# A change to a kernel

A Trainium2 kernel in raw Bass. Each change is traced through the code before it is run; then its result is given, and at the end why.

## The inputs

From the reference program:

~~~python
D_MODEL = 1024
BATCH = 1
SEQ = 256
DEPTH = 1
DA_HEADS = 4
DA_HD = 64
DA_WIDTH = DA_HEADS * 2 * DA_HD
ML_HEADS = 4
ML_HD = 128
ML_WIDTH = ML_HEADS * ML_HD
CONV_W = 4
CHUNK = 64
Q_BLOCK = 128
N_GROUPS = 4
EXPERTS_PER_GROUP = 8
TOP_K = 2
D_EXPERT = 256
EPS = 1e-6
IN_SIZES = (DA_WIDTH, DA_WIDTH, DA_WIDTH,
            2 * ML_WIDTH, ML_WIDTH, ML_WIDTH,
            2 * ML_HEADS,
            D_MODEL, D_MODEL)
N_IN = sum(IN_SIZES)
kernel_name = 'hybrid_diffattn_mlstm_hmoe_adaln'
_drawn_inputs = setup_inputs
def setup_inputs(seed: int = 0) -> dict:
    key = jax.random.key(seed)
    ks = jax.random.split(key, 32)
    L, D, G, E, F = DEPTH, D_MODEL, N_GROUPS, EXPERTS_PER_GROUP, D_EXPERT
    nrm = lambda k, shape, s: jax.random.normal(k, shape, jnp.float32) * s
    f_bias = jnp.broadcast_to(jnp.linspace(3.0, 6.0, ML_HEADS, dtype=jnp.float32), (L, ML_HEADS))
    b_if = jnp.concatenate([nrm(ks[5], (L, ML_HEADS), 0.1),
                            f_bias + nrm(ks[6], (L, ML_HEADS), 0.1)], axis=-1)
    return {
        'x': nrm(ks[0], (BATCH, SEQ, D), 1.0),
        'c': nrm(ks[1], (BATCH, D), 1.0),
        'w_ada': nrm(ks[2], (L, D, 6 * D), 0.5 * D ** -0.5),
        'b_ada': nrm(ks[3], (L, 6 * D), 0.01),
        'norm1': 1.0 + nrm(ks[4], (L, D), 0.02),
        'w_in': nrm(ks[7], (L, D, N_IN), D ** -0.5),
        'b_if': b_if,
        'conv_w': nrm(ks[8], (L, CONV_W, 2 * ML_WIDTH), CONV_W ** -0.5),
        'conv_b': nrm(ks[9], (L, 2 * ML_WIDTH), 0.01),
        'lam_q1': nrm(ks[10], (L, DA_HD), 0.1),
        'lam_k1': nrm(ks[11], (L, DA_HD), 0.1),
        'lam_q2': nrm(ks[12], (L, DA_HD), 0.1),
        'lam_k2': nrm(ks[13], (L, DA_HD), 0.1),
        'diff_norm': 1.0 + nrm(ks[14], (L, 2 * DA_HD), 0.02),
        'mlstm_norm': 1.0 + nrm(ks[15], (L, ML_HD), 0.02),
        'w_br_a': nrm(ks[16], (L, DA_WIDTH, D), DA_WIDTH ** -0.5),
        'w_br_m': nrm(ks[17], (L, ML_WIDTH, D), ML_WIDTH ** -0.5),
        'w_out': nrm(ks[18], (L, D, D), D ** -0.5),
        'norm2': 1.0 + nrm(ks[19], (L, D), 0.02),
        'w_rg': nrm(ks[20], (L, D, G), D ** -0.5),
        'b_rg': nrm(ks[21], (L, G), 0.01),
        'w_re': nrm(ks[22], (L, D, G * E), D ** -0.5),
        'b_re': nrm(ks[23], (L, G * E), 0.01),
        'w_e1': nrm(ks[24], (L, G, E, D, F), D ** -0.5),
        'w_e3': nrm(ks[25], (L, G, E, D, F), D ** -0.5),
        'w_e2': nrm(ks[26], (L, G, E, F, D), F ** -0.5),
        'norm_f': 1.0 + nrm(ks[27], (D,), 0.02),
    }
def setup_inputs(seed=0):
    import zlib
    import numpy as np
    out = dict(_drawn_inputs(seed))
    spreads = {}
    factors = {'b_ada': 4.398,
     'norm1': 6.064,
     'conv_b': 64.0,
     'lam_q1': 8.0,
     'lam_q2': 4.417,
     'diff_norm': 8.0,
     'mlstm_norm': 8.0,
     'norm2': 4.487,
     'b_rg': 8.0,
     'b_re': 8.0,
     'norm_f': 9.676}
    for name, (base, spread) in spreads.items():
        noise = np.random.default_rng([zlib.crc32(name.encode()), seed]).standard_normal(out[name].shape)
        drawn = base * np.exp(spread * noise) if base else spread * noise
        out[name] = __import__('jax').numpy.asarray(drawn.astype(out[name].dtype))
    for name, factor in factors.items():
        out[name] = (out[name] * factor).astype(out[name].dtype)
    return out
~~~

## The kernel

This version passes the check below. Parts that the changes do not touch are left out, as marked.

~~~python
from contextlib import ExitStack
import numpy as np
import concourse.bass as bass
from concourse import mybir
F32 = mybir.dt.float32
I32 = mybir.dt.int32
U32 = mybir.dt.uint32
ALU = mybir.AluOpType
ACT = mybir.ActivationFunctionType
AX = mybir.AxisListType
P = 128
D, T = 1024, 256
KD, TT = D // P, T // P
HEADS, DA_HD = 4, 64
EPS = 1e-6
G, E, F = 4, 8, 256
NE = G * E
QUAD = 4
NQ = NE // QUAD
CAP = P // QUAD
# ... lines 21 to 31 left out
def unit_list():
# ... lines 33 to 37 left out
    units += [("ada", 4096 + 256 * i) for i in range(4)]
    units += [("out", 256 * i) for i in range(4)]
# ... lines 40 to 73 stand in the diff
    out = np.zeros((P, NCONST), np.float32)
    def put(name, value):
        c0, shape = CONSTS[name]
        out[:, c0:c0 + int(np.prod(shape))] = np.broadcast_to(value, (P,) + shape).reshape(P, -1)
# ... lines 78 to 83 left out
    ali = np.where(dist >= 0, -slopes[:, None, None] * dist, NEG).transpose(1, 0, 2)
    put("alibi", np.concatenate([ali[:, :, P:], ali], axis=2))
    tri = np.where(i[None, :] >= i[:, None], 0.0, NEG)
# ... lines 87 to 96 stand in the diff
        def sb(name, shape, dt=F32):
            return ctx.enter_context(nc.sbuf_tensor(name, [P] + list(shape), dt))
# ... lines 99 to 103 left out
        xn = sb("xn", [TT, D])
        hT = sb("hT", [KD, T])
# ... lines 106 to 115 left out
        tmp = sb("tmp", [2, 512])
# ... lines 117 to 120 left out
        b_r = sb("b_r", [G + NE])
        w_r = sb("w_r", [KD, G + NE])
# ... lines 123 to 132 left out
        gt1b = att[:, 0:1024]
        gt2b = att[:, 1024:2048]
        nfb = att[:, 2048:3072]
# ... lines 136 to 142 stand in the diff
        pgate = spare[:, 256:512].rearrange("p (t e n) -> p t e n", t=TT, e=QUAD)
        ptg = spare[:, 512:1024].rearrange("p (b t n) -> p b t n", b=2, t=TT)
        grow = o[:].rearrange("p a (b n) -> p (a b) n", b=2)
# ... lines 146 to 148 left out
        junk = hT[:].rearrange("p a n -> p (a n)")
        def K(name):
            c0, shape = CONSTS[name]
            ap = const[:, c0:c0 + int(np.prod(shape))]
            if len(shape) == 2:
                return ap.rearrange("p (a b) -> p a b", a=shape[0])
            if len(shape) == 3:
                return ap.rearrange("p (a b c) -> p a b c", a=shape[0], b=shape[1])
            return ap
        ident, ones = K("ident"), K("ones")
        def col(name, i=0, n=1):
            r0 = ROWS[name][0]
            return cols[:, r0 + i:r0 + i + n]
        small_at, small = [0], {}
        def S(name, n=1):
            if name not in small:
                small[name] = (small_at[0], n)
                small_at[0] += n
            a, n = small[name]
            return sm[:, a:a + n]
        r_at, r_names = [0], {}
        def R(name, *shape):
            if name not in r_names:
                r_names[name] = (r_at[0], shape)
                r_at[0] += int(np.prod(shape))
            a, shape = r_names[name]
            ap = router[:, a:a + int(np.prod(shape))]
            if len(shape) == 2:
                return ap.rearrange("p (a b) -> p a b", a=shape[0])
            if len(shape) == 3:
                return ap.rearrange("p (a b c) -> p a b c", a=shape[0], b=shape[1])
            return ap
# ... lines 181 to 183 left out
        def pb(job):
            return bank[JOB[job] % 8]
        def full(job):
            return bank_full[JOB[job] % 8], JOB[job] // 8 + 1
        def free(job):
            return bank_free[JOB[job] % 8], JOB[job] // 8 + 1
        def filled(ins, job):
            ins.then_inc(bank_full[JOB[job] % 8], 1)
        def release(ins, job):
            ins.then_inc(bank_free[JOB[job] % 8], 1)
        x_in, const_in, const2_in, c_in, vec_in, bc_in, nf_in, gt1_in, gt2_in, wr_in, out_done = (
            sem(n) for n in ("x_in", "const_in", "const2_in", "c_in", "vec_in", "bc_in", "nf_in", "gt1_in", "gt2_in", "wr_in", "out_done"))
        landed = [sem(f"landed{i}") for i in range(RING)]
        used = sem("used")
# ... lines 198 to 204 stand in the diff
        s = {n: sem(n) for n in names}
        w_ada = t["w_ada"][0].rearrange("(k p) n -> p k n", p=P)
# ... lines 207 to 217 left out
        def _(sp):
# ... lines 219 to 224 left out
            for n, (kind, c0) in enumerate(UNITS):
                if n >= RING:
                    sp.wait_ge(*full(UNIT_JOB[n - RING]))
# ... lines 228 to 237 left out
            def load_quad(q, it):
                for u in range(QU):
                    sp.wait_ge(used, it * QU + (u - QU + 1))
# ... lines 241 to 257 left out
        def _(pool):
# ... lines 259 to 261 left out
        def _(act):
            chain = [0]
            def link(ins):
                chain[0] += 1
                ins.then_inc(act_chain, 1)
                act.wait_ge(act_chain, chain[0])
# ... lines 268 to 284 left out
            for tt in range(TT):
                act.activation(junk[:, tt * D:(tt + 1) * D], x[:, tt, :], ACT.Square,
                               accum_out=S("ms1", TT)[:, tt:tt + 1]).then_inc(s["sq"], 1)
# ... lines 288 to 308 left out
            for h in range(HEADS):
                for c in range(2):
                    act.wait_ge(s["smax"], 2 * h + c + 1)
                    act.activation(sc[:, h % 2, c, 0:P], sc[:, h % 2, c, 0:P], ACT.Exp,
                                   bias=S(f"nmx{h % 2}", 4)[:, 2 * c:2 * c + 1],
                                   accum_out=S(f"Z{h % 2}", 4)[:, 2 * c:2 * c + 1])
                    act.activation(sc[:, h % 2, c, P:384], sc[:, h % 2, c, P:384], ACT.Exp,
                                   bias=S(f"nmx{h % 2}", 4)[:, 2 * c + 1:2 * c + 2],
                                   accum_out=S(f"Z{h % 2}", 4)[:, 2 * c + 1:2 * c + 2]).then_inc(s["pexp"], 1)
# ... lines 318 to 323 left out
            for h in range(HEADS):
# ... lines 325 to 329 left out
                act.activation(wts[h][:, T:384], wts[h][:, T:384], ACT.Exp,
                               bias=S("ccol", 16)[:, 4 + h:5 + h]).then_inc(s["wexp"], 1)
# ... lines 332 to 341 left out
            for i in range(4):
                act.wait_ge(s["conv_out"], i + 1)
                pair = mqk[:, 2 * i:2 * i + 2, :].rearrange("p a n -> p (a n)")
# ... lines 345 to 351 left out
            for tt in range(TT):
                act.wait_ge(*full(f"o{tt}"))
                for h in range(HEADS):
                    ins = act.activation(o[:, tt, h * P:(h + 1) * P], pb(f"o{tt}")[:, h * P:(h + 1) * P], ACT.Square,
                                         accum_out=S("ms2", 8)[:, tt * 4 + h:tt * 4 + h + 1])
# ... lines 357 to 359 left out
            for i in range(4):
                act.wait_ge(*full(f"ga{i}"))
                release(act.activation(ga[:, 2 * i:2 * i + 2, :], pb(f"ga{i}")[:].rearrange("p (a n) -> p a n", a=2),
                                       ACT.Sigmoid), f"ga{i}")
            for h in range(HEADS):
                act.wait_ge(*free(f"num{h}"))
                for tt in range(TT):
                    ins = act.activation(tmp[:, 0, (2 * h + tt) % 4 * P:((2 * h + tt) % 4 + 1) * P],
                                         osig[:, tt, h * P:(h + 1) * P], ACT.Square,
                                         accum_out=S("ms3", 8)[:, tt * 4 + h:tt * 4 + h + 1])
# ... lines 370 to 375 left out
            for i in range(2):
                act.wait_ge(*full(f"yaT{i}"))
                release(act.activation(yT[:, 2 * i:2 * i + 2, :], pb(f"yaT{i}")[:].rearrange("p (a n) -> p a n", a=2),
                                       ACT.Identity, scale=S("dgain", 1), bias=0.0), f"yaT{i}")
            act.wait_ge(*full("num2"))
            act.wait_ge(*full("num3"))
            act.dma_start(gt2b, t["b_ada"][0, 5 * D:6 * D].partition_broadcast(P)).then_inc(gt2_in, 16)
            act.dma_start(nfb, t["norm_f"].partition_broadcast(P)).then_inc(nf_in, 16)
            for i in range(4):
                act.wait_ge(*full(f"gm{i}"))
                release(act.activation(gm2[:, 2 * i:2 * i + 2, :], pb(f"gm{i}")[:].rearrange("p (a n) -> p a n", a=2),
                                       ACT.Sigmoid), f"gm{i}")
            for i in range(2):
# ... lines 389 to 408 stand in the diff
                               bias=R("ngmax", TT)[:, tt:tt + 1],
                               accum_out=R("gsum", TT)[:, tt:tt + 1]).then_inc(s["rexp"], 1)
            act.wait_ge(s["lg_r"], 2)
            act.activation(R("e2", TT), R("dv", TT), ACT.Exp).then_inc(s["rexp"], 1)
            act.memzero(outs2[:, 0:512]).then_inc(s["o_act"], 1)
            def gather_half(b, half, count):
                act.wait_ge(s["g_full"], count)
                for j in range(4):
                    k = 4 * half + j
                    ins = act.activation(xg[:, b, k, :], bank[4][:, j * P:(j + 1) * P], ACT.Identity,
                                         bias=S("B2", KD)[:, k:k + 1], scale=S("A2", KD)[:, k:k + 1])
                ins.then_inc(s["g_evac"], 1)
            def quad(it, b):
                act.wait_ge(used, it * QU + UP_UNITS)
# ... lines 423 to 425 left out
                act.wait_ge(used, it * QU + QU)
                act.wait_ge(s["scat"], it + 1)
                act.activation(outs2[:, 0:512], bank[6][:], ACT.Copy).then_inc(s["o_act"], 1)
# ... lines 429 to 440 left out
            act.activation(S("one_k", 1), ones[:, 0:1], ACT.Copy).then_inc(s["act_end"], 1)
            for tt in range(TT):
                act.wait_ge(s["x3"], 2 * tt + 2)
                act.activation(junk[:, tt * D:(tt + 1) * D], x[:, tt, :], ACT.Square,
                               accum_out=S("ms5", TT)[:, tt:tt + 1]).then_inc(s["sq5"], 1)
# ... lines 446 to 448 left out
        def _(dve):
            chain = [0]
            def link(ins):
                chain[0] += 1
                ins.then_inc(dve_chain, 1)
                dve.wait_ge(dve_chain, chain[0])
# ... lines 455 to 460 stand in the diff
            link(dve.reciprocal(S("r1", TT), S("std1", TT)))
            for tt in range(TT):
                dve.tensor_scalar(xn[:, tt, :], x[:, tt, :], S("r1", TT)[:, tt:tt + 1], None,
                                  ALU.mult).then_inc(s["xn_r"], 1)
            dve.wait_ge(*full("vT"))
# ... lines 466 to 490 stand in the diff
            dve.wait_ge(s["mod1"], 2)
            for i in range(2, 4):
                dve.wait_ge(*full(f"xT{i}"))
# ... lines 494 to 498 left out
            dve.wait_ge(s["lexp"], 1)
            link(dve.tensor_tensor(S("nlam", 1), S("lexp", 2)[:, 1:2], S("lexp", 2)[:, 0:1], ALU.subtract))
            link(dve.tensor_scalar(S("nlam2", 1), S("nlam", 1), -LAMBDA_INIT, None, ALU.add))
            dve.wait_ge(*full("if"))
# ... lines 503 to 505 left out
            dve.wait_ge(*full("ifT"))
            release(dve.tensor_copy(grow[0:4, 0:2, :], pb("ifT")[0:4, :].rearrange("p (a n) -> p a n", a=2)), "ifT")
            dve.wait_ge(*free("ifT"))
# ... lines 509 to 511 left out
            for i in range(2):
                dve.wait_ge(*full(f"v{i}"))
                release(dve.tensor_copy(v[:, :, 256 * i:256 * i + 256],
                                        pb(f"v{i}")[:].rearrange("p (t n) -> p t n", t=2)), f"v{i}")
            dve.wait_ge(*free("v1"))
# ... lines 517 to 595 left out
            def decay(h):
                dve.wait_ge(s["wexp"], h + 1)
                job = f"ms{h}"
                dve.wait_ge(*full(job))
                release(dve.scalar_tensor_tensor(out=wts[h], in0=pb(job)[:, 0:384], scalar=P ** -0.5,
                                                 in1=wts[h], op0=ALU.mult, op1=ALU.mult), job)
            def hidden(h):
                job = f"num{h}"
                dve.wait_ge(*full(job))
# ... lines 605 to 625 left out
            dve.tensor_scalar(S("var3", 8), S("ms3", 8), 1.0 / P, EPS, ALU.mult, ALU.add).then_inc(s["var3"], 1)
            dve.wait_ge(s["std3"], 1)
            link(dve.reciprocal(S("r3", 8), S("std3", 8)))
            for tt in range(TT):
# ... lines 630 to 644 stand in the diff
                dve.wait_ge(*full(job))
                release(dve.tensor_tensor(view, pb(job)[:].rearrange("p (a n) -> p a n", a=2), view, ALU.mult), job)
            for i in range(4):
                job, view, va = f"brm{i}", gm2[:, 2 * i:2 * i + 2, :], ga[:, 2 * i:2 * i + 2, :]
                dve.wait_ge(*free(f"gm{i}"))
                dve.wait_ge(*full(job))
# ... lines 651 to 701 stand in the diff
            link(dve.tensor_copy(gi, idx[:, 0]))
            ohg = R("ohg", TT, G)
            iota8 = K("iota8")
            link(dve.tensor_tensor(ohg, iota8[:, :, 0:G], gi[:, :, 0:1].to_broadcast([P, TT, G]), ALU.is_equal))
            prod = R("prod", TT, G, E)
            e_lg = lg[:, :, G:G + NE].rearrange("p t (g e) -> p t g e", g=G)
            link(dve.tensor_tensor(prod, e_lg, ohg.unsqueeze(3).to_broadcast([P, TT, G, E]), ALU.mult))
            link(dve.tensor_reduce(esel, prod.rearrange("p t g e -> p t e g"), AX.X, ALU.add))
            for tt in range(TT):
                link(dve.max(e_top[:, tt, :], esel[:, tt, :]))
            own(dve.tensor_tensor(R("dv", TT).unsqueeze(2), e_top[:, :, 1:2], e_top[:, :, 0:1], ALU.subtract), "lg_r", 2)
            for tt in range(TT):
                link(dve.max_index(idx[:, 1, tt, :], e_top[:, tt, :], esel[:, tt, :]))
            link(dve.tensor_copy(ei, idx[:, 1]))
            oh1, oh2 = R("oh1", TT, E), R("oh2", TT, E)
# ... lines 717 to 728 left out
            w1, w2 = R("w1", TT), R("w2", TT)
# ... lines 730 to 735 left out
            NX = NE + QUAD
            gate, rank = R("gate", TT, NX), R("rank", TT, NX)
            link(dve.tensor_tensor(R("g32", TT, NE).rearrange("p t (g e) -> p t g e", g=G),
                                   ohg.unsqueeze(3).to_broadcast([P, TT, G, E]),
                                   we.unsqueeze(2).to_broadcast([P, TT, G, E]), ALU.mult))
            link(dve.tensor_copy(gate[:, :, 0:NE], R("g32", TT, NE)))
            link(dve.tensor_copy(gate[:, :, NE:NX], gate[:, :, 0:QUAD]))
            dve.wait_ge(*full("rank"))
            link(dve.scalar_tensor_tensor(out=rank[:, :, 0:NE], in0=pb("rank")[:, 0:2 * NE].rearrange("p (t n) -> p t n", t=2),
                                          scalar=1.0, in1=mask, op0=ALU.add, op1=ALU.mult))
            release(dve.reduce_max(S("cmax", 1)[0:1, :], pb("rank")[0:1, 2 * NE:3 * NE], AX.X), "rank")
            dve.wait_ge(*free("rank"))
# ... lines 748 to 753 stand in the diff
            MC = 2
            def one_hot(at, base, c0):
                dve.tensor_tensor(pone[:], K("slot"), rank[:, :, at].unsqueeze(3).to_broadcast([P, TT, QUAD, CAP]),
                                  ALU.is_equal).then_inc(s["moe_chain"], 1)
# ... lines 758 to 760 left out
            def quad(q, it, b):
                dve.wait_ge(s["pt_full"], it + 1)
                one_hot(bass.ds(q * QUAD + QUAD, QUAD), it * MC, 2)
                dve.wait_ge(s["sig_r"], it + 1)
                dve.tensor_tensor(act_a, bank[5][:, 0:F], sig, ALU.mult).then_inc(s["moe_chain"], 1)
                dve.wait_ge(s["moe_chain"], it * MC + 3)
                dve.tensor_tensor(hid, bank[5][:, F:2 * F], act_a, ALU.mult).then_inc(s["hid_done"], 1)
                dve.wait_ge(s["pt_full"], it + 2)
                dve.tensor_copy(hidT.rearrange("p f n -> p (f n)"), bank[4][:, T:2 * T]).then_inc(s["hT_evac"], 1)
                dve.wait_ge(s["scat"], it + 1)
                dve.tensor_copy(ptg[:, 1 - b].rearrange("p t n -> p (t n)"), bank[4][:, 0:T]).then_inc(s["pt_evac"], 1)
                dve.wait_ge(used, it * QU + QU)
# ... lines 773 to 775 left out
            dve.tensor_copy(ptg[:, 0].rearrange("p t n -> p (t n)"), bank[4][:, 0:T]).then_inc(s["pt_evac"], 1)
# ... lines 777 to 781 left out
            with dve.If(over > 0):
                with dve.Fori(1, PASSES) as p:
                    dve.tensor_scalar(rank, rank, -float(CAP), None, ALU.add).then_inc(s["r_chain"], 1)
# ... lines 785 to 791 left out
            for tt in range(TT):
                for c in range(2):
                    n = 2 * tt + c
                    sl = slice(512 * c, 512 * c + 512)
# ... lines 796 to 798 left out
            dve.tensor_scalar(S("var5", TT), S("ms5", TT), 1.0 / D, EPS, ALU.mult, ALU.add).then_inc(s["var5"], 1)
# ... lines 800 to 806 left out
        def _(pe):
            at = [0]
            def take(job):
                n = JOB[job]
                if n >= 8:
                    pe.wait_ge(bank_free[n % 8], n // 8)
                return bank[n % 8]
            def next_unit(k):
                n = at[0]
                at[0] += 1
                pe.wait_ge(landed[n % RING], 16 * (n // RING + 1))
# ... lines 818 to 829 stand in the diff
                    for k in range(nk):
                        ins = pe.matmul(ps[:, j * T:(j + 1) * T], w[:, k, (j0 + j) * P:(j0 + j + 1) * P], src(k),
                                        start=(k == 0), stop=(k == nk - 1))
                filled(ins, job)
            def proj(job, src, w):
# ... lines 835 to 839 left out
                filled(ins, job)
            hsrc = lambda k: hT[:, k, :]
# ... lines 842 to 847 stand in the diff
            for i in range(4):
                ps = take(f"xT{i}")
                for j in range(2):
                    for tt in range(TT):
# ... lines 852 to 860 stand in the diff
            pe.wait_ge(bc_in, 96)
            ps = take("if")
# ... lines 863 to 867 left out
            for i in range(4):
                if i == 1:
                    ps = take("ifT")
                    pe.wait_ge(*free("if"))
# ... lines 872 to 879 left out
            for i in range(4):
                pe.wait_ge(*free(f"qk{i}"))
# ... lines 882 to 893 left out
            for j, row in enumerate((2, 0)):
                for tt in range(TT):
                    ins = pe.transpose(ps[:, 8 * j + 4 * tt:8 * j + 4 * tt + 4], grow[0:4, row, tt * P:(tt + 1) * P],
                                       ident[0:4, 0:4])
            filled(ins, "cols")
# ... lines 899 to 905 stand in the diff
                proj(f"mv{i}", hsrc, next_unit(8))
            po = [take("o0"), take("o1")]
            pe.wait_ge(*free("v0"))
            pe.wait_ge(*free("v1"))
# ... lines 910 to 915 left out
            def times_v(h):
                pe.wait_ge(*free(f"aT{h}"))
# ... lines 918 to 966 left out
            for i in range(2):
                ps = take(f"yaT{i}")
                pe.wait_ge(*free("o0"))
                pe.wait_ge(*free("o1"))
# ... lines 971 to 977 left out
            for i in range(2):
                ps = take(f"ymT{i}")
                pe.wait_ge(s["hn_r"], 2)
                for j in range(2):
                    for tt in range(TT):
                        h = 2 * i + j
# ... lines 984 to 991 stand in the diff
                for u in range(2):
# ... lines 993 to 1022 stand in the diff
            tri = K("tri")
            pe.matmul(ps[:, 0:NE], tri, m[:, 0, :], start=True, stop=True)
# ... lines 1025 to 1054 left out
                ins.then_inc(s["pt_full"], 1)
            def arrived(w, e, it):
# ... lines 1057 to 1077 stand in the diff
                            if c == 1 and f == 1:
                                ins.then_inc(used, 1)
# ... lines 1080 to 1087 stand in the diff
                pe.wait_ge(s["o_act"], it + 1)
                pe.wait_ge(s["o_dve"], it + 1)
                scatter(1 - b, False, False).then_inc(s["scat"], 1)
                pe.wait_ge(s["g_evac"], it * 2 + 3)
                gather(1)
                pe.wait_ge(s["g_evac"], it * 2 + 4)
# ... lines 1094 to 1102 stand in the diff
            pe.wait_ge(s["g_evac"], 2)
            turn(False)
# ... lines 1105 to 1135 left out
~~~

## The check

Each version is built for the chip and then run in the instruction-level simulator with its race detector on. The run must end, and the outputs must be finite and agree with the reference within bounds. A version can fail by a data race, a semaphore race, a deadlock, NaN or inf, wrong values, a read of memory that it has not written, or a refusal by the build. The simulator fills memory that was never written with NaN and refuses most reads of bytes that still belong to an earlier tile.

## Change 1, to the kernel above

~~~diff
--- before.py
+++ after.py
@@ -40,34 +40,32 @@
     units += [("ada", 5120 + 256 * i) for i in range(4)]
     return units
 def unit_jobs():
-    jobs = [f"ada{i // 2}" for i in range(8)]
+    jobs = ["ada0"] * 4 + ["ada1"] * 4
     jobs += [f"qk{i}" for i in range(4)] + ["v0", "v1"] + [f"ml{i}" for i in range(4)]
     jobs += ["mv0", "mv1", "mo0", "mo1"] + [f"ga{i}" for i in range(4)] + [f"gm{i}" for i in range(4)]
-    jobs += [f"ada{4 + i // 2}" for i in range(8)] + ["bra1", "bra3", "brm1", "brm3"]
-    jobs += [f"ada{8 + i // 2}" for i in range(4)] + [f"wo{i}" for i in range(4)]
-    return jobs + [f"ada{10 + i // 2}" for i in range(4)]
+    jobs += ["ada2"] * 4 + ["ada3"] * 4 + ["bra1", "bra3", "brm1", "brm3"]
+    return jobs + ["ada4"] * 4 + [f"wo{i}" for i in range(4)] + ["ada5"] * 4
 UNITS = unit_list()
 NPRE = len(UNITS)
-QUAD_UNITS = [("w1", 0), ("w1", 1), ("w3", 0), ("w3", 1), ("w1", 2), ("w1", 3), ("w3", 2), ("w3", 3),
-              ("w2", 0), ("w2", 1), ("w2", 2), ("w2", 3)]
+QUAD_UNITS = [(w, e) for w in ("w1", "w3", "w2") for e in range(QUAD)]
 UP_UNITS = 8
 QU = len(QUAD_UNITS)
 QUAD_POS = {u: i for i, u in enumerate(QUAD_UNITS)}
-JOBS = (["cT", "vT"] + [f"xT{i}" for i in range(4)] + [f"ada{i}" for i in range(4)] + ["if"]
+JOBS = (["cT", "ada0", "ada1", "vT"] + [f"xT{i}" for i in range(4)] + ["adaT0", "adaT1", "if"]
         + ["qk0", "ifT", "qk1", "qk2", "qk3"]
         + ["v0", "v1"] + [f"s{i}" for i in range(8)] + [f"ml{i}" for i in range(4)]
         + ["cols", "Mb0", "Mb1", "mv0", "mv1", "o0", "o1", "aT0", "aT1", "mo0", "aT2", "aT3", "mo1"]
         + ["ga0", "ga1", "ms0", "ms1", "ga2", "num0", "ms2", "num1", "ms3", "ga3", "num2", "num3"]
         + ["yaT0", "yaT1"] + [f"gm{i}" for i in range(4)]
-        + ["ymT0", "ymT1"] + [f"ada{i}" for i in range(4, 8)]
+        + ["ymT0", "ymT1", "ada2", "ada3", "gt1b0", "gt1b1", "adaT3"]
         + [f"bra{i}" for i in range(4)] + [f"brm{i}" for i in range(4)]
-        + ["ada8", "ada9"] + [f"wo{i}" for i in range(4)] + ["ada10", "ada11"]
-        + [f"x2T{i}" for i in range(4)] + ["lg", "rank"])
+        + ["ada4", "wo0", "adaT4", "wo1", "rb", "wo2", "x2T0", "wo3", "x2T1", "ada5", "x2T2", "x2T3", "lg",
+           "gt2b0", "gt2b1", "rank"])
 UNIT_JOB = unit_jobs()
 JOB = {n: i for i, n in enumerate(JOBS)}
 CONSTS, NCONST = {}, 0
 for _name, _shape in (("ident", (P,)), ("ones", (P,)), ("tri", (P,)), ("alibi", (HEADS, 384)), ("mask", (384,)),
-                      ("slot", (TT, QUAD, CAP)), ("iota8", (TT, 8)), ("sel", (HEADS, P))):
+                      ("slot", (TT, QUAD, CAP)), ("iota8", (TT, 8))):
     CONSTS[_name] = (NCONST, _shape)
     NCONST += int(np.prod(_shape))
 def constants():
@@ -87,10 +85,6 @@
     put("mask", np.concatenate([tri, np.zeros((P, P)), tri], axis=1))
     put("slot", np.arange(CAP)[None, None, None, :])
     put("iota8", np.arange(8)[None, None, :])
-    sel = np.zeros((P, HEADS, P))
-    for h in range(HEADS):
-        sel[h, h] = 1.0
-    put("sel", sel)
     return out
 def build(nc, t, out):
     with ExitStack() as ctx:
@@ -136,7 +130,8 @@
         yT = qkT
         sig, act_a, hid = tmp[:, 0, 0:F], tmp[:, 0, F:2 * F], tmp[:, 1, 0:F]
         hidT = WT[:].rearrange("p b n -> p (b n)")[:, 0:2 * P].rearrange("p (f n) -> p f n", f=2)
-        scratch = sb("scratch", [P])
+        arow = sb("arow", [2, 256])
+        rbias = sb("rbias", [G + NE])
         lamv = tmp[:, 0, 0:4 * DA_HD].rearrange("p (a n) -> p a n", a=4)
         spare = const[:, CONSTS["alibi"][0]:CONSTS["alibi"][0] + 1024]
         pone = spare[:, 0:256].rearrange("p (t e n) -> p t e n", t=TT, e=QUAD)
@@ -198,7 +193,7 @@
         dve_chain, act_chain = sem("dve_chain"), sem("act_chain")
         names = ["sq", "var", "std", "xn_r", "cols_r", "mod1", "gates", "gexp", "gln", "grows", "conv_out", "mqk_r",
                  "smax", "pexp", "a_r", "emn", "warg", "wexp", "pv", "h_sq", "var2", "std2", "hn_r", "var3", "std3",
-                 "mod2", "merged", "lexp", "lam_e", "x2", "sq2", "var4", "std4", "x2n", "lg_r",
+                 "arow_r", "mod2", "wr_r", "merged", "lexp", "lam_e", "x2", "sq2", "var4", "std4", "x2n", "xT_r", "lg_r",
                  "rexp", "mask_r", "flag_r", "pads", "x3", "sq5", "var5", "std5", "y_out",
                  "g_full", "g_evac", "pg_ready", "pt_full", "pt_evac", "sig_r", "hid_done", "hT_evac",
                  "o_act", "o_dve", "scat", "act_end", "dve_end", "moe_chain", "y_full", "r_chain"]
@@ -389,20 +384,20 @@
                 act.wait_ge(*full(f"ymT{i}"))
                 release(act.activation(yT[:, 4 + 2 * i:6 + 2 * i, :], pb(f"ymT{i}")[:].rearrange("p (a n) -> p a n", a=2),
                                        ACT.Identity, scale=col("mlstm_norm"), bias=0.0), f"ymT{i}")
-            act.wait_ge(s["x2"], 4)
-            for tt in range(TT):
-                act.activation(junk[:, tt * D:(tt + 1) * D], x[:, tt, :], ACT.Square,
-                               accum_out=S("ms4", TT)[:, tt:tt + 1]).then_inc(s["sq2"], 1)
+            for i in range(4):
+                act.wait_ge(s["x2"], i + 1)
+                for tt in range(TT):
+                    ins = act.activation(tmp[:, 1, 0:256], x[:, tt, 256 * i:256 * i + 256], ACT.Square,
+                                         accum_out=S("ms4", 8)[:, 2 * i + tt:2 * i + tt + 1])
+                    if i < 3 or tt == 0:
+                        link(ins)
+                if i == 3:
+                    ins.then_inc(s["sq2"], 1)
+                act.wait_ge(*full(f"x2T{i}"))
+                release(act.activation(hT[:, 2 * i:2 * i + 2, :], pb(f"x2T{i}")[:].rearrange("p (a n) -> p a n", a=2),
+                                       ACT.Copy), f"x2T{i}")
             act.wait_ge(s["var4"], 1)
             act.activation(S("std4", TT), S("var4", TT), ACT.Sqrt).then_inc(s["std4"], 1)
-            act.wait_ge(s["sq2"], 2)
-            for i in range(2):
-                act.wait_ge(*full(f"x2T{i}"))
-                for j in range(2):
-                    k = 2 * i + j
-                    ins = act.activation(hT[:, k, :], pb(f"x2T{i}")[:, j * T:(j + 1) * T], ACT.Identity,
-                                         bias=S("B2", KD)[:, k:k + 1], scale=S("A2", KD)[:, k:k + 1])
-                release(ins, f"x2T{i}")
             act.wait_ge(s["lg_r"], 1)
             for tt in range(TT):
                 act.activation(R("gexp", TT, G)[:, tt, :], R("lg", TT, 36)[:, tt, 0:G], ACT.Exp,
@@ -455,6 +450,24 @@
             def own(ins, name, n):
                 ins.then_inc(s[name], 1)
                 dve.wait_ge(s[name], n)
+            def rows(i):
+                dve.wait_ge(*full(f"ada{i}"))
+                if i >= 2:
+                    last = {2: "adaT0", 3: "adaT1", 4: "gt1b1", 5: "adaT3"}[i]
+                    dve.wait_ge(*full(last))
+                release(dve.tensor_copy(arow[:, i % 2, :], pb(f"ada{i}")[:, 0:256]), f"ada{i}")
+            def columns(dst, i):
+                dve.wait_ge(*full(f"adaT{i}"))
+                turned = pb(f"adaT{i}")[:, 0:256].rearrange("p (j u r) -> p u j r", j=2, u=4)[:, :, :, 0]
+                release(dve.tensor_tensor(dst.rearrange("p (u j) -> p u j", u=4), turned,
+                                          col("b_ada", 8 * i, 8).rearrange("p (u j) -> p u j", u=4), ALU.add),
+                        f"adaT{i}")
+                dve.wait_ge(*free(f"adaT{i}"))
+            def spread(dst, g):
+                for i in range(2):
+                    job, sl = f"gt{g}b{i}", slice(512 * i, 512 * i + 512)
+                    dve.wait_ge(*full(job))
+                    release(dve.tensor_tensor(dst[:, sl], pb(job)[:], dst[:, sl], ALU.add), job)
             dve.wait_ge(s["sq"], 2)
             dve.tensor_scalar(S("var1", TT), S("ms1", TT), 1.0 / D, EPS, ALU.mult, ALU.add).then_inc(s["var"], 1)
             dve.wait_ge(s["std"], 1)
@@ -466,25 +479,16 @@
             release(dve.tensor_copy(cols[:], pb("vT")[:, 0:NROWS]), "vT")
             dve.wait_ge(*free("vT"))
             dve.tensor_scalar(S("dgain", 1), col("diff_norm"), 1.0 - LAMBDA_INIT, None, ALU.mult).then_inc(s["cols_r"], 1)
+            rows(0)
+            rows(1)
             dve.wait_ge(bc_in, 96)
             for i in range(2):
                 ins = dve.tensor_tensor_reduce(lamv[:, 2 * i, :], lamv[:, 2 * i, :], lamv[:, 2 * i + 1, :], 1.0, 0.0,
                                                ALU.mult, ALU.add, S("ldot", 2)[:, i:i + 1])
             ins.then_inc(s["lam_e"], 1)
-            def columns(dst, job, i0):
-                dve.wait_ge(*full(job))
-                for j in range(4):
-                    ins = dve.tensor_tensor_reduce(scratch[:], pb(job)[:, j * P:(j + 1) * P], ident, 1.0, 0.0,
-                                                   ALU.mult, ALU.add, dst[:, i0 + j:i0 + j + 1])
-                    if j == 3:
-                        release(ins, job)
-                        dve.wait_ge(*free(job))
-                    else:
-                        link(ins)
             m1 = S("m1", 16)
-            for i in range(4):
-                columns(m1, f"ada{i}", 4 * i)
-            link(dve.tensor_tensor(m1, m1, col("b_ada", 0, 16), ALU.add))
+            columns(m1[:, 0:8], 0)
+            columns(m1[:, 8:16], 1)
             dve.tensor_copy(S("B1", KD), m1[:, 0:8]).then_inc(s["mod1"], 1)
             dve.scalar_tensor_tensor(out=S("A1", KD), in0=m1[:, 8:16], scalar=1.0, in1=col("norm1", 0, 8),
                                      op0=ALU.add, op1=ALU.mult).then_inc(s["mod1"], 1)
@@ -630,15 +634,13 @@
                 view = osig[:, tt, :].rearrange("p (h n) -> p h n", h=4)
                 dve.tensor_tensor(view, view, S("r3", 8)[:, 4 * tt:4 * tt + 4].unsqueeze(2).to_broadcast([P, 4, P]),
                                   ALU.mult).then_inc(s["hn_r"], 1)
+            rows(2)
+            rows(3)
             dve.wait_ge(gt1_in, 16)
-            for i in range(2):
-                job, sl = f"ada{4 + i}", slice(512 * i, 512 * i + 512)
-                dve.wait_ge(*full(job))
-                release(dve.tensor_tensor(gt1b[:, sl], pb(job)[:], gt1b[:, sl], ALU.add), job)
-            B2 = S("B2", KD)
-            for i in range(2):
-                columns(B2, f"ada{6 + i}", 4 * i)
-            dve.tensor_tensor(B2, B2, col("b_ada", 24, 8), ALU.add).then_inc(s["mod2"], 1)
+            spread(gt1b, 1)
+            B2, A2 = S("B2", KD), S("A2", KD)
+            columns(B2, 3)
+            dve.tensor_copy(S("B2_r", KD), B2).then_inc(s["mod2"], 1)
             for i in range(4):
                 job, view = f"bra{i}", ga[:, 2 * i:2 * i + 2, :]
                 dve.wait_ge(*free(f"ga{i}"))
@@ -651,51 +653,50 @@
                 release(dve.tensor_tensor(view, pb(job)[:].rearrange("p (a n) -> p a n", a=2), view, ALU.mult), job)
                 dve.wait_ge(*free(job))
                 dve.tensor_tensor(va, va, view, ALU.add).then_inc(s["merged"], 1)
-            A2 = S("A2", KD)
-            for i in range(2):
-                columns(A2, f"ada{8 + i}", 4 * i)
-            link(dve.tensor_tensor(A2, A2, col("b_ada", 32, 8), ALU.add))
-            own(dve.scalar_tensor_tensor(out=A2, in0=A2, scalar=1.0, in1=col("norm2", 0, 8),
-                                         op0=ALU.add, op1=ALU.mult), "mod2", 2)
-            for i in range(4):
+            def residual(i):
                 dve.wait_ge(*full(f"wo{i}"))
+                if i >= 1:
+                    dve.wait_ge(s["x2"], i)
                 g = gt1b[:, 256 * i:256 * i + 256].unsqueeze(1).to_broadcast([P, TT, 256])
                 tv = tmp[:, 0, :].rearrange("p (t n) -> p t n", t=2)
                 release(dve.tensor_tensor(tv, pb(f"wo{i}")[:].rearrange("p (t n) -> p t n", t=2), g, ALU.mult), f"wo{i}")
                 dve.wait_ge(*free(f"wo{i}"))
                 xv = x[:, :, 256 * i:256 * i + 256]
                 own(dve.tensor_tensor(xv, xv, tv, ALU.add), "x2", i + 1)
-            dve.wait_ge(gt2_in, 16)
-            for i in range(2):
-                job, sl = f"ada{10 + i}", slice(512 * i, 512 * i + 512)
-                dve.wait_ge(*full(job))
-                release(dve.tensor_tensor(gt2b[:, sl], pb(job)[:], gt2b[:, sl], ALU.add), job)
-            dve.wait_ge(s["sq2"], 2)
-            dve.tensor_scalar(S("var4", TT), S("ms4", TT), 1.0 / D, EPS, ALU.mult, ALU.add).then_inc(s["var4"], 1)
+            rows(4)
+            residual(0)
+            columns(A2, 4)
+            own(dve.scalar_tensor_tensor(out=A2, in0=A2, scalar=1.0, in1=col("norm2", 0, 8),
+                                         op0=ALU.add, op1=ALU.mult), "mod2", 2)
+            residual(1)
+            dve.wait_ge(wr_in, 64)
+            dve.wait_ge(*full("rb"))
+            release(dve.tensor_tensor(rbias[:], pb("rb")[:, 0:G + NE], b_r[:], ALU.add), "rb")
+            dve.wait_ge(*free("rb"))
+            for k in range(KD):
+                dve.tensor_scalar(w_r[:, k, :], w_r[:, k, :], A2[:, k:k + 1], None, ALU.mult).then_inc(s["wr_r"], 1)
+            residual(2)
+            residual(3)
+            dve.wait_ge(s["sq2"], 1)
+            link(dve.tensor_reduce(S("ms4s", TT), S("ms4", 8).rearrange("p (i t) -> p t i", t=TT), AX.X, ALU.add))
+            dve.tensor_scalar(S("var4", TT), S("ms4s", TT), 1.0 / D, EPS, ALU.mult, ALU.add).then_inc(s["var4"], 1)
             dve.wait_ge(s["std4"], 1)
             link(dve.reciprocal(S("r4", TT), S("std4", TT)))
+            lg, g8 = R("lg", TT, 36), R("g8", TT, 8)
+            link(dve.memset(g8, -3.0e38))
+            dve.wait_ge(*full("lg"))
+            release(dve.tensor_tensor(lg, pb("lg")[:, 0:72].rearrange("p (t n) -> p t n", t=2),
+                                      S("r4", TT).unsqueeze(2).to_broadcast([P, TT, 36]), ALU.mult), "lg")
+            dve.wait_ge(*free("lg"))
+            link(dve.tensor_tensor(lg, lg, rbias[:].unsqueeze(1).to_broadcast([P, TT, 36]), ALU.add))
+            link(dve.tensor_copy(g8[:, :, 0:G], lg[:, :, 0:G]))
+            g_top, e_top, esel = R("g_top", TT, 8), R("e_top", TT, 8), R("esel", TT, 8)
+            for tt in range(TT):
+                link(dve.max(g_top[:, tt, :], g8[:, tt, :]))
+            dve.tensor_scalar(R("ngmax", TT).unsqueeze(2), g_top[:, :, 0:1], -1.0, None, ALU.mult).then_inc(s["lg_r"], 1)
             for tt in range(TT):
                 dve.tensor_scalar(xn[:, tt, :], x[:, tt, :], S("r4", TT)[:, tt:tt + 1], None,
                                   ALU.mult).then_inc(s["x2n"], 1)
-            for i in range(2, 4):
-                dve.wait_ge(*full(f"x2T{i}"))
-                for j in range(2):
-                    k = 2 * i + j
-                    ins = dve.tensor_scalar(hT[:, k, :], pb(f"x2T{i}")[:, j * T:(j + 1) * T], S("A2", KD)[:, k:k + 1],
-                                            S("B2", KD)[:, k:k + 1], ALU.mult, ALU.add)
-                release(ins, f"x2T{i}")
-            lg, g8 = R("lg", TT, 36), R("g8", TT, 8)
-            link(dve.memset(g8, -3.0e38))
-            dve.wait_ge(wr_in, 64)
-            dve.wait_ge(*full("lg"))
-            release(dve.tensor_tensor(lg, pb("lg")[:, 0:72].rearrange("p (t n) -> p t n", t=2),
-                                      b_r[:].unsqueeze(1).to_broadcast([P, TT, 36]), ALU.add), "lg")
-            dve.wait_ge(*free("lg"))
-            link(dve.tensor_copy(g8[:, :, 0:G], lg[:, :, 0:G]))
-            g_top, e_top, esel = R("g_top", TT, 8), R("e_top", TT, 8), R("esel", TT, 8)
-            for tt in range(TT):
-                link(dve.max(g_top[:, tt, :], g8[:, tt, :]))
-            dve.tensor_scalar(R("ngmax", TT).unsqueeze(2), g_top[:, :, 0:1], -1.0, None, ALU.mult).then_inc(s["lg_r"], 1)
             for tt in range(TT):
                 link(dve.max_index(idx[:, 0, tt, :], g_top[:, tt, :], g8[:, tt, :]))
             gi, ei = R("gi", TT, 8), R("ei", TT, 8)
@@ -748,6 +749,9 @@
             dve.tensor_scalar(flag[0:1, :], S("cmax", 1)[0:1, :], CAP + 0.5, None, ALU.is_gt).then_inc(s["flag_r"], 1)
             link(dve.tensor_scalar(rank[:, :, 0:NE], rank[:, :, 0:NE], -1.0, None, ALU.add))
             link(dve.tensor_scalar(rank[:, :, NE:NX], rank[:, :, 0:QUAD], -float(CAP), None, ALU.add))
+            rows(5)
+            dve.wait_ge(gt2_in, 16)
+            spread(gt2b, 2)
             dve.memset(ptg[:, 1], 0.0).then_inc(s["pt_evac"], 1)
             dve.memset(outs2[:, 512:1024], 0.0).then_inc(s["o_dve"], 1)
             dve.memset(hid, 0.0).then_inc(s["hid_done"], 1)
@@ -818,12 +822,27 @@
                 return unit(n, k)
             def ada(i):
                 ps = take(f"ada{i}")
-                for u in range(2):
-                    w = next_unit(8)
-                    for k in range(KD):
-                        ins = pe.matmul(ps[:, u * 256:(u + 1) * 256], S("cs", 8)[:, k:k + 1].to_broadcast([P, P]),
-                                        w[:, k, :], start=(k == 0), stop=(k == KD - 1))
+                w = [next_unit(8) for _ in range(4)]
+                for k in range(KD):
+                    for u in range(4):
+                        ins = pe.matmul(ps[32 * u:32 * u + 32, 0:256], S("cs", 8)[:, k:k + 1].to_broadcast([P, 32]),
+                                        w[u][:, k, :], start=(k == 0), stop=(k == KD - 1), tile_position=(0, 32 * u))
                 filled(ins, f"ada{i}")
+            def ada_turn(i):
+                ps = take(f"adaT{i}")
+                pe.wait_ge(*free(f"ada{i}"))
+                for j in range(2):
+                    ins = pe.transpose(ps[:, j * P:(j + 1) * P], arow[:, i % 2, j * P:(j + 1) * P], ident)
+                filled(ins, f"adaT{i}")
+            def ada_spread(i, g):
+                for half in range(2):
+                    ps = take(f"gt{g}b{half}")
+                    pe.wait_ge(*free(f"ada{i}"))
+                    for j in range(2):
+                        u = 2 * half + j
+                        ins = pe.matmul(ps[:, j * 256:(j + 1) * 256], ident[:, 32 * u:32 * u + 1].to_broadcast([P, P]),
+                                        arow[:, i % 2, :], start=True, stop=True)
+                    filled(ins, f"gt{g}b{half}")
             def proj_T(job, src, w, j0=0, nk=KD):
                 ps = take(job)
                 for j in range(2):
@@ -842,6 +861,9 @@
             pe.wait_ge(const_in, 16)
             pe.wait_ge(c_in, 16)
             filled(pe.transpose(take("cT")[:, 0:8], vrows[0:8, :], ident[0:8, 0:8]), "cT")
+            pe.wait_ge(*free("cT"))
+            ada(0)
+            ada(1)
             pe.wait_ge(vec_in, 112)
             filled(pe.transpose(take("vT")[:, 0:NROWS], vrows[0:NROWS, :], ident[0:NROWS, 0:NROWS]), "vT")
             pe.wait_ge(s["xn_r"], 2)
@@ -852,9 +874,8 @@
                         k = 2 * i + j
                         ins = pe.transpose(ps[:, j * T + tt * P:j * T + (tt + 1) * P], xn[:, tt, k * P:(k + 1) * P], ident)
                 filled(ins, f"xT{i}")
-            pe.wait_ge(*free("cT"))
-            for i in range(4):
-                ada(i)
+            ada_turn(0)
+            ada_turn(1)
             for i in range(3):
                 pe.wait_ge(*free(f"xT{i}"))
             pe.wait_ge(*free("xT3"))
@@ -899,7 +920,7 @@
             for i in range(2):
                 ps = take(f"Mb{i}")
                 for j in range(2):
-                    ins = pe.matmul(ps[:, j * T:(j + 1) * T], K("sel")[0:4, 2 * i + j, :], grow[0:4, 3, :],
+                    ins = pe.matmul(ps[:, j * T:(j + 1) * T], ident[0:4, 2 * i + j:2 * i + j + 1].to_broadcast([4, P]), grow[0:4, 3, :],
                                     start=True, stop=True)
                 filled(ins, f"Mb{i}")
             for i in range(2):
@@ -984,8 +1005,10 @@
                         ins = pe.transpose(ps[:, j * T + tt * P:j * T + (tt + 1) * P], osig[:, tt, h * P:(h + 1) * P],
                                            ident)
                 filled(ins, f"ymT{i}")
-            for i in range(4, 8):
-                ada(i)
+            ada(2)
+            ada(3)
+            ada_spread(2, 1)
+            ada_turn(3)
             for name, y0 in (("a", 0), ("m", 4)):
                 pe.wait_ge(*free(f"y{name}T0"))
                 pe.wait_ge(*free(f"y{name}T1"))
@@ -993,30 +1016,45 @@
                     w = next_unit(4)
                     for i in range(2):
                         proj_T(f"br{name}{2 * u + i}", lambda k: yT[:, y0 + k, :], w, 2 * i, 4)
-            for i in range(8, 10):
-                ada(i)
+            ada(4)
             pe.wait_ge(s["merged"], 4)
-            for i in range(4):
+            def out_proj(i):
                 proj(f"wo{i}", lambda k: ga[:, k, :], next_unit(8))
-            for i in range(10, 12):
-                ada(i)
-            pe.wait_ge(s["x2n"], 2)
-            for i in range(4):
+            def turn_x(i):
                 ps = take(f"x2T{i}")
+                pe.wait_ge(s["x2"], i + 1)
                 for j in range(2):
                     for tt in range(TT):
                         k = 2 * i + j
-                        ins = pe.transpose(ps[:, j * T + tt * P:j * T + (tt + 1) * P], xn[:, tt, k * P:(k + 1) * P], ident)
+                        ins = pe.transpose(ps[:, j * T + tt * P:j * T + (tt + 1) * P], x[:, tt, k * P:(k + 1) * P], ident)
                 filled(ins, f"x2T{i}")
+            out_proj(0)
+            ada_turn(4)
+            out_proj(1)
+            ps = take("rb")
+            pe.wait_ge(wr_in, 64)
+            pe.wait_ge(s["mod2"], 1)
+            for k in range(KD):
+                ins = pe.matmul(ps[:, 0:G + NE], S("B2", KD)[:, k:k + 1].to_broadcast([P, P]), w_r[:, k, :],
+                                start=(k == 0), stop=(k == KD - 1))
+            filled(ins, "rb")
+            out_proj(2)
+            turn_x(0)
+            out_proj(3)
+            turn_x(1)
+            ada(5)
+            turn_x(2)
+            turn_x(3)
             for i in range(4):
                 pe.wait_ge(*free(f"x2T{i}"))
-            pe.wait_ge(wr_in, 64)
+            pe.wait_ge(s["wr_r"], KD)
             ps = take("lg")
             for tt in range(TT):
                 for k in range(KD):
                     ins = pe.matmul(ps[:, tt * 36:(tt + 1) * 36], hT[:, k, tt * P:(tt + 1) * P], w_r[:, k, :],
                                     start=(k == 0), stop=(k == KD - 1))
             filled(ins, "lg")
+            ada_spread(5, 2)
             ps = take("rank")
             pe.wait_ge(s["mask_r"], 1)
             m = R("mask", TT, NE)
@@ -1057,21 +1095,21 @@
                 n = NPRE + QUAD_POS[(w, e)]
                 pe.wait_ge(landed[n % RING], it * 16 + 16 * (n // RING + 1))
                 return unit(n, 2 if w == "w2" else 8)
-            def up(pair, it, b):
+            def up(it, b):
                 for m_, w in enumerate(("w1", "w3")):
-                    wt = {e: arrived(w, e, it) for e in pair}
+                    wt = [arrived(w, e, it) for e in range(QUAD)]
                     for k in range(KD):
-                        for e in pair:
+                        for e in range(QUAD):
                             ins = pe.matmul(bank[5][e * CAP:(e + 1) * CAP, m_ * F:(m_ + 1) * F],
                                             xg[:, b, k, e * CAP:(e + 1) * CAP], wt[e][:, k, :],
                                             start=(k == 0), stop=(k == KD - 1), tile_position=(0, e * CAP))
                             if k == KD - 1:
                                 ins.then_inc(used, 1)
-            def down(pair, it):
-                wt = {e: arrived("w2", e, it) for e in pair}
+            def down(it):
+                wt = [arrived("w2", e, it) for e in range(QUAD)]
                 for c in range(2):
                     for f in range(2):
-                        for e in pair:
+                        for e in range(QUAD):
                             ins = pe.matmul(bank[6 + c][e * CAP:(e + 1) * CAP, :], hidT[:, f, e * CAP:(e + 1) * CAP],
                                             wt[e][:, f, 512 * c:512 * c + 512], start=(f == 0), stop=(f == 1),
                                             tile_position=(0, e * CAP))
@@ -1080,8 +1118,7 @@
             def quad(it, b):
                 pe.wait_ge(s["g_evac"], it * 2 + 2)
                 pe.wait_ge(s["hid_done"], it + 1)
-                up((0, 1), it, b)
-                up((2, 3), it, b)
+                up(it, b)
                 pe.wait_ge(s["pg_ready"], it + 2)
                 pe.wait_ge(s["pt_evac"], it + 2)
                 gather(0)
@@ -1094,9 +1131,9 @@
                 pe.wait_ge(s["hid_done"], it + 2)
                 turn(True)
                 pe.wait_ge(s["hT_evac"], it + 1)
-                down((0, 1), it)
-                down((2, 3), it)
+                down(it)
             pe.wait_ge(s["pg_ready"], 1)
+            pe.wait_ge(s["x2n"], 2)
             gather(0)
             pe.wait_ge(s["g_evac"], 1)
             gather(1)
~~~

### Trace

1. Inventory, in diff order.
- `unit_jobs`: each ada job now owns four ring units. `QUAD_UNITS`: order becomes w1, w3, w2, each over e 0..3. `JOBS`: new names and indices, hence new banks. `CONSTS` drops `sel`.
- SBUF: `scratch` goes; `arow` [2,256] and `rbias` [36] come. Semaphores `arow_r`, `wr_r`, `xT_r` are added.
- ACT: sums of squares per 256-column slice into `tmp[:, 1, 0:256]`, and all four x2T copies into `hT`.
- DVE: helpers `rows`, `columns`, `spread`; router weights scaled in place; the bias goes into `rbias`; `xn` is written later; `rows(5)` and `spread(gt2b, 2)` stand after the rank work.
- PE: `ada` on four column tiles; `ada_turn`, `ada_spread`, `turn_x`, `rb`; Mb from `ident`; `ada_spread(5, 2)` before `rank`; `up` and `down` over four experts; the `x2n` wait moves to before `gather(0)`.

2. Job indices. cT 0, ada0 1, ada1 2, vT 3, xT0..3 4..7, adaT0 8, adaT1 9, if 10. The old list also had `if` at 10, so everything up to ymT1 (62) keeps its bank. Then ada2 63, ada3 64, gt1b0 65, gt1b1 66, adaT3 67, bra 68..71, brm 72..75, ada4 76, wo0 77, adaT4 78, wo1 79, rb 80, wo2 81, x2T0 82, wo3 83, x2T1 84, ada5 85, x2T2 86, x2T3 87, lg 88, gt2b0 89, gt2b1 90, rank 91. The PE's calls take them in this order, so fills of each bank stay in order.

3. `ada`: does `start` on one tile wipe another? The outputs are `ps[32 * u:32 * u + 32, 0:256]`, one quadrant per u. The Trainium skill's PSUM page says that on trn2 a first matmul clears bits over the bank and the quadrants written, so the four groups are independent. K = 128, M = 32 and column tile 32u match the output start. Sound.

4. `ada_turn` indices. Partition 32u of `arow` holds columns 256u..256u+255. Transposed half j puts value 256u + 128j + p at column 128j + 32u, so chunk 2u+j. `turned` picks (j, u, r=0) and `dst` is `(u j)`; for u=3, j=1 that is chunk 7. The bias `8 * i` gives 24 and 32 for i = 3 and 4, equal to the removed offsets. In `ada_spread`, the column `ident[:, 32 * u]` selects row 32u, landing at 512*half + 256j = 256u. Values agree.

5. Is `arow` overwritten early? Slot 0: `rows(2)` waits adaT0 full and `rows(4)` waits gt1b1 full. Slot 1: `rows(3)` waits adaT1 and `rows(5)` waits adaT3. Each is the slot's last reader. Every reader waits `free(ada{i})`, attached to the copy itself. Closed.

6. First phase progress. PE runs cT, waits free cT, ada0, ada1, vT, xT, adaT0 (bank 0, after cT), adaT1 (bank 1, after ada0), if (bank 2, after ada1). DVE reads vT, then runs rows(0), rows(1), columns 0 and 1. Neither ada0 nor ada1 needs DVE. No cycle there.

7. Middle phase. PE: ada2, ada3, gt1b0, which waits free ada2. DVE reaches `rows(2)` after `hn_r`, which PE needed for ymT earlier, and `rows(3)` precedes `spread(gt1b, 1)`. adaT3 waits free ada3, already released. For ada4, PE passes `merged` 4, then runs wo0 and waits free ada4; DVE runs `rows(4)` right after the merge loop. It progresses.

8. Router weights. PE's `rb` reads unscaled `w_r` after `wr_in` 64 and `B2` after `mod2` 1, which follows B2's completion. DVE scales `w_r` only after full rb and its own wait on free rb; the lg matmuls wait `wr_r` 8. Then lg = r4 * (x · A2w) + rbias, equal to the old expression. No overwrite precedes a read.

9. ACT slices. `tmp[:, 1, 0:256]` writes are linked up to (i=3, tt=0), and the last raises `sq2` to 1, which DVE awaits before reducing `ms4`. Column 2i+tt is viewed `p t i`: correct sums. `residual` writes only `tmp[:, 0]`, and the `hid` memset comes after `sq2`. `turn_x(i)` waits `x2` i+1. PE waits all four x2T frees before lg reads `hT`.

10. Quad order. `used` rises for w1 e0..3, w3 e0..3, w2 e0..3, the new list's positions; the ACT wait at 8 still covers all of w1 and w3. `it * 16` with twelve units per quad implies a ring of twelve, enough for four held units. Mb's `ident` column broadcast equals `sel`. Space: `arow` adds 2048 bytes and `rbias` 144, while `sel` gives back 2048 and `scratch` 512, so these shrink. The `sm` width is left out; its growth cannot be judged.

11. Who releases ada5 before PE needs it? PE after the lg fill runs `ada_spread(5, 2)`: `take("gt2b0")` (89, bank 1, count 11, met by wo2's release), then `pe.wait_ge(*free(f"ada{i}"))`. For ada5, 85 % 8 = 5 and 85 // 8 + 1 = 11, so it waits `bank_free[5] >= 11`. Bank 5's jobs are 5, 13, 21, 29, 37, 45, 53, 61, 69, 77 and 85: exactly eleven, so only ada5's own release gives the eleventh.

12. Where is that release? `release(dve.tensor_copy(arow[:, i % 2, :], ...), f"ada{i}")` inside `rows`, called for 5 only in the hunk after the rank adjustments. Above it on the same DVE stream stands `dve.wait_ge(*full("rank"))`, target `bank_full[3] >= 12` (91 // 8 + 1).

13. Can another fill meet that count? Bank 3's jobs are 3, 11, 19, 27, 35, 43, 51, 59, 67, 75, 83 and 91, twelve in all. The twelfth is rank, whose matmuls and fill stand on PE after `ada_spread(5, 2)`. PE therefore waits for `rows(5)`, DVE waits for rank, and neither can pass. `rows` is a new name, so unchanged omitted lines cannot call it.

14. Does either side stop sooner? DVE has full lg and all its router inputs, so it gets to raise the mask and then reaches the rank wait; `mask_r` being raised does not help, since PE has not reached its wait on it. The engines' instruction streams are separate, each in program order at its waits, so no reordering saves this.

15. Weighing: the arithmetic, slot reuse and bank order hold in the printed lines. The ada5/rank cycle occurs on every schedule, before any MoE output. The forecast is a hang, with PE on `bank_free[5]` and DVE on `bank_full[3]`; the unseen `sm` width is the only lesser doubt.

Verdict before the run: it deadlocks (chance of passing: 2 in 100).

### Result

The version deadlocked.

~~~text
DeadlockException: Deadlock detected!
simulate(): machine quiescent with 26 timeline(s) still parked — deadlock:
  core 0 I-1231: parked on SemWait { wait: SyncWait { sync_type: semaphore, id: 103, ant_name: Some("bank_full3"), wait_mode: sem_ge_imm, wait_value: Some(12), wait_reg: None }, receive_overhead_ns: 7 }
  core 0 I-2550: parked on SemWait { wait: SyncWait { sync_type: semaphore, id: 113, ant_name: Some("bank_free5"), wait_mode: sem_ge_imm, wait_value: Some(11), wait_reg: None }, receive_overhead_ns: 29 }
  core 0 I-3235: parked on SemWait { wait: SyncWait { sync_type: semaphore, id: 96, ant_name: Some("barrier_Pool_Activation_PE_DVE_SP_gather"), wait_mode: sem_ge_imm, wait_value: Some(4), wait_reg: None }, receive_overhead_ns: 8 }
  core 0 I-3238: parked on SemWait { wait: SyncWait { sync_type: semaphore, id: 139, ant_name: Some("used"), wait_mode: sem_ge_reg, wait_value: None, wait_reg: Some("SP_tmp_183") }, receive_overhead_ns: 0 }
[cut]
~~~

## Trying a fix

Steps 11 to 13 found this fault. In the cut message, I-1231 on `bank_full3` at 12 is DVE's rank wait; I-2550 on `bank_free5` at 11 is PE's wait in `ada_spread(5, 2)`. DVE must copy ada5 before waiting for rank.

~~~diff
--- before.py
+++ after.py
@@ -742,4 +742,5 @@
             link(dve.tensor_copy(gate[:, :, 0:NE], R("g32", TT, NE)))
             link(dve.tensor_copy(gate[:, :, NE:NX], gate[:, :, 0:QUAD]))
+            rows(5)
             dve.wait_ge(*full("rank"))
             link(dve.scalar_tensor_tensor(out=rank[:, :, 0:NE], in0=pb("rank")[:, 0:2 * NE].rearrange("p (t n) -> p t n", t=2),
@@ -750,5 +751,4 @@
             link(dve.tensor_scalar(rank[:, :, 0:NE], rank[:, :, 0:NE], -1.0, None, ALU.add))
             link(dve.tensor_scalar(rank[:, :, NE:NX], rank[:, :, 0:QUAD], -float(CAP), None, ALU.add))
-            rows(5)
             dve.wait_ge(gt2_in, 16)
             spread(gt2b, 2)
~~~

`rows(5)` needs only full ada5 and full adaT3, both filled on PE before lg. Its release is the eleventh of bank 5, so PE can fill gt2b0, gt2b1 and rank. `spread(gt2b, 2)` still precedes the memsets that start expert work. No job, bank or size changes, and the build already accepted the space. The remaining risk is a fault in the expert phase that the hang hid, where several lines are left out. Chance of passing: 86 in 100.

The patched version passed the check.

The run confirms that copying ada5 above the rank wait ends the hang and that no second fault follows in the simulator; the patched version was not run on a chip. The patch cures the fault and gives up nothing of the change. The cause's "DVE must copy ada5 before waiting for rank" is too strong: PE could instead fill rank ahead of `ada_spread(5, 2)`. `JOBS` could stay as it is, since rank, gt2b0 and gt2b1 lie in banks 3, 1 and 2 and each bank's fills would keep their order. No run tested that.

## Why change 1 failed

Two streams that each wait in program order hang when each one's missing increment stands behind the other's wait. That follows from the order of the printed lines. Before the change, no PE matmul read a DVE copy of ada10 or ada11. PE did wait for `x2n`, which DVE raises after its adds of those two jobs into `gt2b`, but those adds stood above the rank wait on DVE, so there was no cycle.

A chip would hang too: the Trainium skill's page on debugging hangs lists an unsatisfiable set of semaphore waits as a cause. Not run there.

The trace in hindsight. The forecast was right, and by the true cause. Steps 11 to 13 decided it, and their counts hold when recounted. Step 2 is too wide where it says that everything up to ymT1 keeps its bank: that holds from `if` (10) on, while vT moved from 1 to 3 and xT0..3 from 2..5 to 4..7, which does no harm. Step 10 inferred a ring of twelve and left the `sm` width open; the version built and ran to the deadlock, and the patched version keeps the same `S` names and passes, so the width is no fault. Step 14 rested on left-out lines for `mask_r`; the parked `bank_full3` wait bears out that DVE got to the rank wait. The trace named no second fault, and the patched version's pass showed none.

To carry over. When a matmul on PE begins to read a DVE copy of an earlier PSUM job, find where on the DVE stream that copy stands. Check that no wait above it needs, directly or through another engine, an increment that PE issues after the new wait.
